# A change to a kernel

A Trainium2 kernel in raw Bass. Each change is traced through the code before it is run; then its result is given, and at the end why.

## The inputs

From the reference program:

~~~python
D_MODEL = 1024
BATCH = 1
SEQ = 256
DEPTH = 2
HEAD_DIM = 64
POOL_WINDOWS = (2, 4, 8, 16)
POOL_GROUPS = 4
POOL_GROUP_DIM = 64
POOL_WIDTH = POOL_GROUPS * POOL_GROUP_DIM
DIFF_HEADS = 4
DIFF_V_DIM = 2 * HEAD_DIM
DIFF_QK_WIDTH = DIFF_HEADS * 2 * HEAD_DIM
DIFF_WIDTH = DIFF_HEADS * DIFF_V_DIM
SB_HEADS = 4
SB_WIDTH = SB_HEADS * HEAD_DIM
FOX_HEADS = 4
FOX_WIDTH = FOX_HEADS * HEAD_DIM
N_BRANCHES = 4
BRANCH_WIDTHS = (POOL_WIDTH, DIFF_WIDTH, SB_WIDTH, FOX_WIDTH)
MIX_WIDTH = POOL_WIDTH + DIFF_WIDTH + SB_WIDTH + FOX_WIDTH
IN_SPLITS = (POOL_WIDTH,
             DIFF_QK_WIDTH, DIFF_QK_WIDTH, DIFF_WIDTH,
             SB_WIDTH, SB_WIDTH, SB_WIDTH,
             FOX_WIDTH, FOX_WIDTH, FOX_WIDTH, FOX_HEADS,
             N_BRANCHES * D_MODEL)
D_IN = sum(IN_SPLITS)
D_FF = -(-(8 * D_MODEL) // (3 * 256)) * 256
Q_BLOCK = 128
ROPE_THETA = 10000.0
NORM_EPS = 1e-6
kernel_name = 'hybrid_gated_parallel_mixers'
_drawn_inputs = setup_inputs
def setup_inputs(seed: int = 0) -> dict:
    key = jax.random.key(seed)
    ks = jax.random.split(key, 22)
    branch_row_scale = jnp.concatenate(
        [jnp.full((w,), w ** -0.5, jnp.float32) for w in BRANCH_WIDTHS])[:, None]
    return {
        'x': _normal(ks[0], (BATCH, SEQ, D_MODEL), 1.0),
        'attn_norm': 1.0 + _normal(ks[1], (DEPTH, D_MODEL), 0.02),
        'ffn_norm': 1.0 + _normal(ks[2], (DEPTH, D_MODEL), 0.02),
        'w_in': _normal(ks[3], (DEPTH, D_MODEL, D_IN), D_MODEL ** -0.5),
        'b_gate': _normal(ks[4], (DEPTH, N_BRANCHES, D_MODEL), 0.1),
        'b_forget': 3.0 + _normal(ks[5], (DEPTH, FOX_HEADS), 0.5),
        'pool_w': _normal(ks[6], (DEPTH, POOL_GROUPS, POOL_GROUP_DIM, POOL_GROUP_DIM), POOL_GROUP_DIM ** -0.5),
        'pool_scale': 1.0 + _normal(ks[7], (DEPTH, POOL_WIDTH), 0.02),
        'diff_q_norm': 1.0 + _normal(ks[8], (DEPTH, HEAD_DIM), 0.02),
        'diff_k_norm': 1.0 + _normal(ks[9], (DEPTH, HEAD_DIM), 0.02),
        'diff_subln': 1.0 + _normal(ks[10], (DEPTH, DIFF_V_DIM), 0.02),
        'lam_q1': _normal(ks[11], (DEPTH, HEAD_DIM), 0.1),
        'lam_k1': _normal(ks[12], (DEPTH, HEAD_DIM), 0.1),
        'lam_q2': _normal(ks[13], (DEPTH, HEAD_DIM), 0.1),
        'lam_k2': _normal(ks[14], (DEPTH, HEAD_DIM), 0.1),
        'fox_q_norm': 1.0 + _normal(ks[15], (DEPTH, HEAD_DIM), 0.02),
        'fox_k_norm': 1.0 + _normal(ks[16], (DEPTH, HEAD_DIM), 0.02),
        'w_branch': _normal(ks[17], (DEPTH, MIX_WIDTH, D_MODEL), 1.0) * branch_row_scale,
        'w_out': _normal(ks[18], (DEPTH, D_MODEL, D_MODEL), D_MODEL ** -0.5),
        'w_ffn_up': _normal(ks[19], (DEPTH, D_MODEL, 2 * D_FF), D_MODEL ** -0.5),
        'w_ffn_down': _normal(ks[20], (DEPTH, D_FF, D_MODEL), D_FF ** -0.5),
    }
def setup_inputs(seed=0):
    import zlib
    import numpy as np
    out = dict(_drawn_inputs(seed))
    spreads = {}
    factors = {'ffn_norm': 3.148,
     'pool_scale': 4.962,
     'diff_q_norm': 5.343,
     'diff_k_norm': 5.142,
     'diff_subln': 5.259,
     'lam_q1': 2.732,
     'lam_q2': 2.81,
     'lam_k2': 2.675,
     'fox_q_norm': 8.0,
     'fox_k_norm': 8.0}
    for name, (base, spread) in spreads.items():
        noise = np.random.default_rng([zlib.crc32(name.encode()), seed]).standard_normal(out[name].shape)
        drawn = base * np.exp(spread * noise) if base else spread * noise
        out[name] = __import__('jax').numpy.asarray(drawn.astype(out[name].dtype))
    for name, factor in factors.items():
        out[name] = (out[name] * factor).astype(out[name].dtype)
    return out
~~~

## The kernel

This version passes the check below. Parts that the changes do not touch are left out, as marked.

~~~python
import math
from contextlib import ExitStack
import numpy as np
import concourse.bass as bass
from concourse import mybir
F32 = mybir.dt.float32
F32R = mybir.dt.float32r
BF16 = mybir.dt.bfloat16
I32 = mybir.dt.int32
ALU = mybir.AluOpType
ACT = mybir.ActivationFunctionType
AX_X = mybir.AxisListType.X
P = 128
TT = 2
SEQ = TT * P
DEPTH = 2
D = 1024
KD = D // P
HD = 64
NC = 512
D_FF = 2816
KF = D_FF // P
# ... lines 23 to 25 left out
LINE = 2048
# ... lines 27 to 29 left out
ITEMS = [
# ... lines 31 to 42 left out
NPAIR = 5
for _p in range(NPAIR):
# ... lines 45 to 69 left out
UNITS = plan_units()
U = len(UNITS)
FIRST = {}
for _u, (_n, _k) in enumerate(UNITS):
    FIRST.setdefault(ITEMS[_n][0], _u)
LAST = {ITEMS[_n][0]: _u for _u, (_n, _k) in enumerate(UNITS)}
# ... lines 76 to 81 left out
AHEAD = 4
# ... lines 83 to 88 left out
def timetable(*entries):
    table = {}
    for slot, stage, *args in entries:
        table.setdefault(slot, []).append((stage, *args))
    return table
MIXING_PE = [
    (9, "tr_ss"), (14, "tr_qk", "dq"), (14, "sb_scores", 0), (18, "sb_sums", 0), (20, "sb_out", 0), (20, "sb_scores", 1),
    (23, "sb_sums", 1), (24, "tr_qk", "dk"), (25, "sb_out", 1), (25, "scores", "diff", 0), (30, "tr_probs", "diff", 0),
    (30, "scores", "diff", 1), (30, "pv", "diff", 0), (35, "cum"), (35, "scores", "diff", 2), (35, "tr_probs", "diff", 1),
    (37, "scores", "diff", 3), (37, "pv", "diff", 1), (39, "tr_probs", "diff", 2), (39, "tr_fox", "fq"), (39, "tr_fox", "fk"),
    (39, "pv", "diff", 2), (39, "tr_forget"), (42, "tr_probs", "diff", 3), (42, "scores", "fox", 0), (42, "pv", "diff", 3),
    (47, "tr_probs", "fox", 0), (47, "scores", "fox", 1), (47, "pool_a"), (47, "pv", "fox", 0), (50, "pool_b"),
# ... lines 101 to 109 stand in the diff
PE_MID = {0: [("tr_norm", "attn", 1, 0), ("tr_norm", "attn", 1, 1)],
          F0 - 4: [("tr_norm", "ffn", 0, 0)],
          F0: [("tr_norm", "ffn", 1, 0), ("tr_norm", "ffn", 1, 1)]}
PE_NEXT = ("tr_norm", "attn", 0, 0)
QK_BANKS = {"dq": "TO", "dk": "AB"}
def stage_parts(stage, *args):
    if stage == "tr_norm":
        which, t, b = args
# ... lines 118 to 124 left out
    if stage in ("cum", "pool_a", "pool_b", "tr_forget"):
        return [((stage,), "T")]
    if stage in ("sb_scores", "sb_sums"):
        return [((stage, args[0]), "AB")]
    if stage == "sb_out":
        return [((stage, args[0]), "O")]
    if stage == "scores":
        kind, h = args
        return [((stage, kind, h), "AB")]
    if stage == "tr_probs":
        return [((stage, *args), "T" if args[0] == "diff" else "TO")]
    if stage == "pv":
        return [((stage, *args), "O")]
    if stage == "tr_diff":
# ... lines 139 to 151 stand in the diff
    (14, "sb_split", 0), (15, "qk_evac", "dq"), (16, "sb_weights", 0), (19, "svfq"), (20, "sb_logs", 1), (21, "sb_split", 1),
    (21, "sb_evac", 0), (21, "fkfv"), (22, "sb_weights", 1), (24, "qk_evac", "dk"), (25, "sb_evac", 1), (25, "dv"),
    (27, "softmax", "diff", 0), (29, "probs_evac", "diff", 0), (30, "pf"), (30, "fox_forget"), (32, "softmax", "diff", 1),
# ... lines 155 to 159 left out
    (56, "diff_evac", 0), (56, "pv_evac", "fox", 1), (60, "sigmoid", 3, 0), (61, "sigmoid", 3, 1), (69, "merged_evac", 0),
    (72, "merged_evac", 1)]
MIXING_DVE = [
# ... lines 163 to 172 left out
    (57, "pv_evac", "fox", 1), (60, "gate", 7), (69, "merged_evac", 0), (71, "merged_evac", 1)]
def evacuations(mixing, *branches):
    norms = [(0, "residual", "down", 1, 1), (0, "gain", "attn", 1, 1),
             (0, "norm_evac", "attn", 0, 0), (0, "norm_evac", "attn", 0, 1), (0, "squares", "attn", 0),
             (1, "norm_evac", "attn", 1, 0), (1, "norm_evac", "attn", 1, 1), (1, "squares", "attn", 1)]
    ffn = [(F0 - 3, "residual", "out", 0, 0), (F0 - 3, "gain", "ffn", 0, 0),
           (F0 - 3, "residual", "out", 0, 1), (F0 - 3, "gain", "ffn", 0, 1),
           (F0 - 1, "residual", "out", 1, 0), (F0 - 1, "gain", "ffn", 1, 0),
           (F0 - 1, "norm_evac", "ffn", 0, 0),
# ... lines 182 to 191 stand in the diff
BRANCHES = [(LAST[("branch", _j, _n)] + 1, "branch", _j, _n) for _j in range(2) for _n in range(4)]
NORM_AHEAD = ("norm_evac", "attn", 0, 0)
ACT_ORDER = evacuations(MIXING_ACT)
DVE_ORDER = evacuations(MIXING_DVE, *BRANCHES)
# ... lines 196 to 214 left out
def constant_blocks():
    q = np.arange(P)
    key, col = q[:, None], q[None, :]
    blocks = {}
# ... lines 219 to 233 left out
    blocks["lam"] = np.tile(np.array(lam), (P, 1))
    blocks["one_minus_lam"] = np.tile(1.0 - np.array(lam), (P, 1))
    src, dst = np.arange(SEQ)[:, None], np.arange(SEQ)[None, :]
# ... lines 237 to 242 left out
def build(nc, x, attn_norm, ffn_norm, w_in, b_gate, w_branch, w_out, w_ffn_up, w_ffn_down, consts, params, turned_x, out):
# ... lines 244 to 250 left out
    with ExitStack() as ctx:
# ... lines 252 to 255 left out
        def signal(name, events, more=0):
            events = list(events)
            semaphore = ctx.enter_context(nc.semaphore(name))
            event_order[id(semaphore)] = {e: i + 1 for i, e in enumerate(events)}
            more_in_first[id(semaphore)] = more
            assert len(event_order[id(semaphore)]) == len(events)
            return semaphore
        def nth(semaphore, layer, event):
            order_in_layer = event_order[id(semaphore)]
            if layer == 0 and event in first_norm:
                return first_norm[event]
            return layer * len(order_in_layer) + order_in_layer[event] + more_in_first[id(semaphore)]
        def sem(name):
            return ctx.enter_context(nc.semaphore(name))
# ... lines 270 to 274 left out
        wide = sb("wide", [P, TT, 4 * D])
# ... lines 276 to 293 left out
        y_norm = {"attn": sb("y_attn", [P, TT]), "ffn": sb("y_ffn", [P, TT])}
# ... lines 295 to 325 left out
        aT = [sb("aT_hi", [P, KF, SEQ], F32R, ffn_area, LINE), sb("aT_lo", [P, KF, SEQ], F32R, ffn_area, LINE)]
# ... lines 327 to 329 left out
        XN, TA, TB, SQ = range(4)
        def xn(which, t):
            at, width = {"dq": (2048, 512), "dk": (0, 512), "fq": (512, 256), "fk": (768, 256), "fox": (512, 512)}[which]
            return wide[:, t, at:at + width]
        pool_u = [v_s[:, t, :] for t in range(TT)]
        pooledT = foxes["fq"][:, :, :]
        first_gain = wide[:, 0, 0:KD]
        first_x = wide[:, 0, KD:KD + KD * SEQ].rearrange("p (k q) -> p k q", k=KD)
        def hn(t):
            return wide[:, t, 0:D]
        gain_row = {"ffn": wide[:, 0, D:2 * D], "attn": wide[:, 1, D:2 * D]}
        def merged(t):
# ... lines 342 to 347 stand in the diff
            a, w = ccol[name]
            return con[:, a:a + w]
        bulk = ctx.enter_context(nc.psum_tensor("bulk", [P, 2, TT, NC], F32))
        bankAB = ctx.enter_context(nc.psum_tensor("bankAB", [P, 2, NC], F32))
        bankT = ctx.enter_context(nc.psum_tensor("bankT", [P, NC], F32))
        bankO = ctx.enter_context(nc.psum_tensor("bankO", [P, NC], F32))
        bank = {"A": bankAB[:, 0, :], "B": bankAB[:, 1, :], "T": bankT[:, :], "O": bankO[:, :]}
        y_attn, y_ffn = y_norm["attn"], y_norm["ffn"]
        def item_bank(layer, n, t):
            return bulk[:, (layer * NITEM + n) % 2, t, :]
        raw_loaded = [sem(f"raw_loaded{s}") for s in range(RAW)]
# ... lines 359 to 362 left out
        stage_done = signal("stage_done", STAGE_EVENTS, -2 * TT)
        lhs_hi = signal("lhs_hi", evac_events(ACT_ORDER), KD - 2 - 2 * TT)
        lhs_lo = signal("lhs_lo", evac_events(DVE_ORDER), KD - 2 * TT)
        warm_ready, bands_loaded = sem("warm_ready"), sem("bands_loaded")
        consts_loaded, params_loaded = sem("consts_loaded"), sem("params_loaded")
        x_loaded = [sem(f"x_loaded{t}") for t in range(TT)]
        turned_x_loaded = [sem(f"turned_x_loaded{e}") for e in range(KD // 2)]
        first_x_loaded, first_tile_hi = [sem(f"first_x_loaded{k}") for k in range(2)], sem("first_tile_hi")
        first_tile_loaded = [sem(f"first_tile_loaded{u}") for u in range(2)]
        first_tile_ready = sem("first_tile_ready")
        gain_loaded = {"attn": sem("attn_gain_loaded"), "ffn": sem("ffn_gain_loaded")}
        bias_loaded = [sem("bias_loaded0"), sem("bias_loaded1")]
        stored, last_sum = sem("stored"), sem("last_sum")
        all_but_last_done, last_columns_done = sem("all_but_last_done"), sem("last_columns_done")
        masks_ready, fills_ready = sem("masks_ready"), sem("fills_ready")
        act_step, vec_step, pool_step = sem("act_step"), sem("vec_step"), sem("pool_step")
# ... lines 379 to 417 left out
        sumsq = {w: signal(f"sumsq_{w}", [(t, j) for t in range(TT) for j in range(2)]) for w in ("attn", "ffn")}
        hn_ready = {w: signal(f"hn_ready_{w}", [(t, j) for t in range(TT) for j in range(2)], -2 * TT if w == "attn" else 0) for w in ("attn", "ffn")}
        y_ready = {w: signal(f"y_ready_{w}", ["y"]) for w in ("attn", "ffn")}
# ... lines 421 to 426 stand in the diff
            else:
                engine.wait_ge(unit_done, nth(unit_done, layer, LAST[name]))
        def released_by(name, t):
            return {
# ... lines 431 to 433 left out
                "out": (x_out, (t, name[1])), "down": (x_down, (t, name[1])),
                "ffg": (ff_gated, (name[1], t)), "ffu": (ff_ready, (name[1], t)), "fflast": (ff_ready, (NPAIR, t)),
# ... lines 436 to 438 left out
        def _(sp):
            filled = [0] * RAW
            def load_unit(g):
# ... lines 442 to 444 left out
                if g >= RAW:
                    sp.wait_ge(lo_ready, nth(lo_ready, *divmod(g - RAW, U)))
                rows = weights[matrix][layer, k * P:(k + 2) * P, :].rearrange("(k p) n -> p k n", p=P)
                at = 0
                for c0, w in columns:
                    sp.dma_start(raw[:, g % RAW, :, at:at + w], rows[:, :, c0:c0 + w]).then_inc(raw_loaded[g % RAW], 16)
                    at += w
                    filled[g % RAW] += 16
            def load_parameters(layer):
                sp.dma_start(parameters[:, :], params[layer]).then_inc(params_loaded, 16)
            def load_turned_x(e):
                part = slice(KD + e * 2 * SEQ, KD + (e + 1) * 2 * SEQ)
                sp.dma_start(wide[:, 0, part], turned_x[:, part]).then_inc(turned_x_loaded[e], 16)
            def load_x(t):
                sp.dma_start(x_sb[:, t, :], x[0, t * P:(t + 1) * P, :]).then_inc(x_loaded[t], 16)
            sp.dma_start(wide[:, 0, 0:KD + SEQ], turned_x[:, 0:KD + SEQ]).then_inc(first_x_loaded[0], 16)
            sp.dma_start(wide[:, 0, KD + SEQ:KD + 2 * SEQ], turned_x[:, KD + SEQ:KD + 2 * SEQ]).then_inc(first_x_loaded[1], 16)
            load_turned_x(1)
            tiles = w_in[0, 2 * P:4 * P, OFF["dq"]:OFF["dq"] + NC].rearrange("(k p) n -> k p n", p=P)
            sp.dma_start(raw[:, 1, 0, :], tiles[0]).then_inc(first_tile_loaded[1], 16)
            sp.dma_start(raw[:, 1, 1, :], tiles[1]).then_inc(raw_loaded[1], 16)
# ... lines 466 to 472 left out
            sp.wait_ge(fills_ready, 1)
            for layer in range(DEPTH):
                for u in range(U):
                    if u in BIAS_AT:
                        g = BIAS_AT.index(u)
                        if g >= 2:
                            sp.wait_ge(gate_ready, nth(gate_ready, layer, (g - 2, 1)))
                        elif layer:
                            sp.wait_ge(gate_ready, nth(gate_ready, layer - 1, (6 + g, 1)))
                        sp.dma_start(bias[:, g % 2, :], b_gate[layer, g // 2, (g % 2) * NC:(g % 2 + 1) * NC]
                                     .partition_broadcast(P)).then_inc(bias_loaded[g % 2], 16)
                    if u == O0 + 5:
                        sp.wait_ge(summed, nth(summed, layer, (1, 1)))
                        sp.dma_start(gain_row["ffn"], ffn_norm[layer].partition_broadcast(P)) \
                            .then_inc(gain_loaded["ffn"], 16)
                        if layer + 1 < DEPTH:
                            sp.dma_start(gain_row["attn"], attn_norm[layer + 1].partition_broadcast(P)) \
                                .then_inc(gain_loaded["attn"], 16)
                    if layer + 1 < DEPTH and u == F0 + 8:
                        sp.wait_ge(gated, nth(gated, layer, (1, 3, 1)))
# ... lines 493 to 498 stand in the diff
                                load_x(t)
                        if u == 3:
                            sp.dma_start(con[:, 0:first_band], consts[:, 0:first_band]).then_inc(consts_loaded, 16)
                        if u == 14:
                            sp.dma_start(con[:, first_band:ncol], consts[:, first_band:ncol]).then_inc(bands_loaded, 16)
                        if u == 4:
                            load_parameters(0)
            for t, j in ((0, 0), (0, 1), (1, 0)):
                half = slice(j * NC, (j + 1) * NC)
                sp.wait_ge(x_down, nth(x_down, DEPTH - 1, (t, j)))
                sp.dma_start(out[0, t * P:(t + 1) * P, half], x_sb[:, t, half]).then_inc(stored, 16)
            sp.wait_ge(last_sum, 1)
            sp.dma_start(out[0, P:SEQ, D - NC:D - NC // 2], x_sb[:, 1, D - NC:D - NC // 2]).then_inc(stored, 16)
            sp.wait_ge(stored, 16 * 5)
        @block.gpsimd
        def _(pool):
# ... lines 515 to 527 left out
            for layer in range(DEPTH):
                pool.wait_ge(params_loaded, 16 * (layer + 1))
                for i in range(2):
# ... lines 531 to 533 left out
                    last = pool.tensor_tensor(ropeB[:, i, :, half:HD], sin[:, :, half:HD], g[:, :, 0:half], ALU.mult)
                last = pool.tensor_scalar(gains[:, 2, :], gains[:, 2, :], HD ** -0.5, None, ALU.mult)
                last.then_inc(tables_ready, 1)
# ... lines 537 to 564 left out
                for t in range(TT):
                    last = pool.tensor_tensor(scratch(t, TB).rearrange("p (h d) -> p h d", h=4),
                                              o_d[:, t, :, :], o_d[:, t, :, :], ALU.mult)
                last.then_inc(o_sq, 1)
# ... lines 569 to 580 left out
        def _(act):
# ... lines 582 to 586 left out
            def split_hi(g):
# ... lines 588 to 591 left out
                if g >= RING:
                    act.wait_ge(unit_done, nth(unit_done, *divmod(g - RING, U)))
                act.activation(w_hi[:, g % RING, :, 0:width], raw[:, g % RAW, :, 0:width], ACT.Copy).then_inc(hi_ready, 1)
            def lhs_part(layer, event, dst, src, scale=None):
                ins = act.activation(dst, src, ACT.Copy) if scale is None else act.activation(dst, src, ACT.Copy, scale=scale)
                ins.then_inc(lhs_hi, 1)
# ... lines 598 to 607 left out
            def norm_evac(layer, which, t, b):
                act.wait_ge(stage_done, nth(stage_done, layer, ("tr_norm", which, t, b)))
# ... lines 610 to 624 left out
            def qk_norm(layer, which):
                if which == "dk":
                    act.wait_ge(stage_done, nth(stage_done, layer, ("tr_ss", 1)))
# ... lines 628 to 639 left out
            def qk_evac(layer, which):
                for t in range(TT):
                    act.wait_ge(stage_done, nth(stage_done, layer, ("tr_qk", which, t)))
# ... lines 643 to 645 left out
            def pool_evac_a(layer):
                act.wait_ge(stage_done, nth(stage_done, layer, ("pool_a",)))
                act.activation(pooledT, bank["T"].rearrange("p (n q) -> p n q", n=2), ACT.Copy).then_inc(pooled, 1)
            def pool_evac_b(layer):
                act.wait_ge(stage_done, nth(stage_done, layer, ("pool_b",)))
                for pr in range(2):
                    lhs_part(layer, ("pool", pr), oT[0][:, pr, :], bank["T"][:, pr * SEQ:(pr + 1) * SEQ], psc[:, pr:pr + 1])
            def ss(layer):
                act.wait_ge(y_ready["attn"], nth(y_ready["attn"], layer, "y"))
# ... lines 655 to 658 left out
            def ss_evac(layer):
                for t in range(TT):
                    act.wait_ge(stage_done, nth(stage_done, layer, ("tr_ss", t)))
# ... lines 662 to 674 left out
            def sb_logs(layer, pair):
                act.wait_ge(stage_done, nth(stage_done, layer, ("sb_scores", pair)))
# ... lines 677 to 684 left out
            def sb_weights(layer, pair):
                act.wait_ge(stage_done, nth(stage_done, layer, ("sb_sums", pair)))
                act.activation(sb1[:, :, :], bankAB[:, :, 0:384], ACT.Exp).then_inc(sb_w, 1)
            def sb_evac(layer, pair):
                act.wait_ge(stage_done, nth(stage_done, layer, ("sb_out", pair)))
# ... lines 690 to 695 left out
            def fox_evac(layer, which):
                act.wait_ge(stage_done, nth(stage_done, layer, ("tr_fox", which)))
                src = bank[{"fq": "A", "fk": "B"}[which]].rearrange("p (h q) -> p h q", h=2)
                act.activation(qT[which][0][:, 0:2, :], src, ACT.Copy).then_inc(qkT_hi, 1)
            def forget_evac(layer):
                act.wait_ge(stage_done, nth(stage_done, layer, ("tr_forget",)))
                act.activation(forgetsT["fq"], bank["T"][:, 0:SEQ], ACT.Copy)
                act.activation(forgetsT["fk"], bank["T"][:, SEQ:2 * SEQ], ACT.Copy).then_inc(forgetsT_ready, 1)
            def softmax(layer, kind, h):
# ... lines 705 to 707 left out
                for b, m in (("A", 0), ("B", 1)):
                    act.activation(expd[:, m, 0:256], bank[b][:, 0:256], ACT.Exp, bias=nmx[:, m:m + 1],
                                   accum_out=den[:, m:m + 1])
                    last = act.activation(expd[:, m, 256:384], bank[b][:, 256:384], ACT.Exp, bias=nmx[:, 2 + m:3 + m],
                                          accum_out=den[:, 2 + m:3 + m])
                last.then_inc(exped, 1)
            def probs_evac(layer, kind, h):
                act.wait_ge(stage_done, nth(stage_done, layer, ("tr_probs", kind, h)))
# ... lines 716 to 719 left out
            def pv_evac(layer, kind, h):
                if kind == "fox":
                    act.wait_ge(stage_done, nth(stage_done, layer, ("pv", kind, h)))
                    lhs_part(layer, ("fox", h), oT[0][:, 8 + h, :], bank["O"][:, 0:SEQ])
            def diff_evac(layer, t):
                act.wait_ge(stage_done, nth(stage_done, layer, ("tr_diff", t)))
# ... lines 726 to 731 left out
            def merged_evac(layer, j):
                for t in range(TT):
                    act.wait_ge(stage_done, nth(stage_done, layer, ("tr_merged", j, t)))
                    lhs_part(layer, ("merged", j, t), hT[0][:, 4 * j:4 * j + 4, t * P:(t + 1) * P],
                             bank[("AB", "TO")[j][t]].rearrange("p (k q) -> p k q", k=4))
            def ff_gate(layer, p):
                item, width = (("ffg", p), NC) if p < NPAIR else ("fflast", 256)
                if p == 0:
                    act.wait_ge(y_ready["ffn"], nth(y_ready["ffn"], layer, "y"))
                for t in range(TT):
                    wait_item(act, layer, item, t)
                    if p >= 2:
                        act.wait_ge(ff_ready, nth(ff_ready, layer, (p - 2, t)))
# ... lines 745 to 755 stand in the diff
                          qk_norm=qk_norm, lambda_sums=lambda_sums, lambdas=nothing, pf=pf, sb_split=sb_split, maxima=nothing,
                          sb_mask=nothing, fox_norm=nothing,
                          fox_forget=fox_forget, qk_evac=qk_evac, cum_evac=nothing, pool_evac_a=pool_evac_a,
                          pool_evac_b=pool_evac_b, ss=ss, ss_evac=ss_evac, sb_logs=sb_logs, svfq=svfq,
# ... lines 760 to 766 stand in the diff
            act.dma_start(raw[:, 0, 0, :], w_in[0, 0:P, OFF["dq"]:OFF["dq"] + NC]).then_inc(first_tile_loaded[0], 16)
            act.dma_start(raw[:, 0, 1, :], w_in[0, P:2 * P, OFF["dq"]:OFF["dq"] + NC]).then_inc(raw_loaded[0], 16)
            act.preload_act_table_set("natural_log_exp_and_others")
            for u in range(2):
# ... lines 771 to 798 left out
            act.dma_start(out[0, P:SEQ, D - NC // 2:D], x_sb[:, 1, D - NC // 2:D]).then_inc(stored, 16)
        @block.vector
        def _(vec):
# ... lines 802 to 811 left out
            def lhs_rest(layer, event, dst, src, high, scale=None):
                vec.wait_ge(lhs_hi, nth(lhs_hi, layer, event))
                if scale is None:
                    ins = vec.tensor_tensor(dst, src, high.bitcast(F32), ALU.subtract)
                else:
                    ins = vec.scalar_tensor_tensor(out=dst, in0=src, scalar=scale, in1=high.bitcast(F32),
                                                   op0=ALU.mult, op1=ALU.subtract)
                ins.then_inc(lhs_lo, 1)
# ... lines 820 to 833 left out
            def mean_square(which, layer, n):
# ... lines 835 to 837 left out
                vec.tensor_scalar(m_[:, n:n + TT], m_[:, n:n + TT], 1.0 / D, EPS, ALU.mult, ALU.add).then_inc(vec_step, 1)
                vec.wait_ge(vec_step, count_step())
            def residual(layer, which, t, j):
# ... lines 841 to 846 left out
            def gain(layer, which, t, j):
# ... lines 848 to 854 left out
                vec.wait_ge(gain_loaded[which], 16 * (layer + (which == "ffn")))
                vec.tensor_tensor(hn(t)[:, half], x_sb[:, t, half], gain_row[which][:, half], ALU.mult) \
                    .then_inc(hn_ready[which], 1)
            def norm_ffn(layer):
                mean_square("ffn", layer, 0)
                rsqrt(TT)
                vec.tensor_copy(y_ffn[:, :], y_[:, 0:TT]).then_inc(y_ready["ffn"], 1)
                vec.wait_ge(y_ready["ffn"], nth(y_ready["ffn"], layer, "y"))
# ... lines 863 to 866 left out
            def head_sums(layer, which):
                for t in range(TT):
                    vec.wait_ge(squares, nth(squares, layer, ("fk" if which == "fox" else which, t)))
                    last = vec.reduce_sum(m_[:, t * 8:(t + 1) * 8], scratch(t, SQ).rearrange("p (h d) -> p h d", d=HD), AX_X)
                last.then_inc(vec_step, 1)
# ... lines 872 to 878 left out
            def head_norm(layer, which):
# ... lines 880 to 882 left out
                for t in range(TT):
                    m = m_[:, t * heads:(t + 1) * heads]
                    last = vec.tensor_scalar(m, m, 1.0 / HD, eps_heads[:, t:t + 1], ALU.mult, ALU.add)
                last.then_inc(vec_step, 1)
# ... lines 887 to 893 left out
                if which == "dq":
                    vec.tensor_copy(y_attn[:, :], y_[:, n:n + TT]).then_inc(y_ready["attn"], 1)
# ... lines 896 to 927 left out
            def cum_evac(layer):
                vec.wait_ge(stage_done, nth(stage_done, layer, ("cum",)))
# ... lines 930 to 973 left out
            def maxima(layer, kind, h):
                vec.wait_ge(stage_done, nth(stage_done, layer, ("scores", kind, h)))
# ... lines 976 to 980 left out
            def softmax(layer, kind, h):
                vec.wait_ge(exped, nth(exped, layer, (kind, h)))
                if (kind, h) != jobs[0]:
                    before = jobs[jobs.index((kind, h)) - 1]
                    vec.wait_ge(stage_done, nth(stage_done, layer, ("tr_probs", *before)))
# ... lines 986 to 988 left out
                if kind == "diff":
# ... lines 990 to 997 left out
                    last = vec.scalar_tensor_tensor(out=probs_diff[:, 256:384], in0=expd[:, 1, 256:384], scalar=r[:, 3:4],
                                                    in1=probs_diff[:, 256:384], op0=ALU.mult, op1=ALU.add)
                else:
                    for i in range(2):
                        vec.tensor_scalar(probs_of["fox"][i][:, 0:256], expd[:, i, 0:256], r[:, i:i + 1], None, ALU.mult)
                        last = vec.tensor_scalar(probs_of["fox"][i][:, 256:384], expd[:, i, 256:384],
                                                 r[:, 2 + i:3 + i], None, ALU.mult)
                last.then_inc(probs_ready, 1)
            def pv_evac(layer, kind, h):
                if kind == "diff":
                    vec.wait_ge(stage_done, nth(stage_done, layer, ("pv", kind, h)))
# ... lines 1009 to 1012 left out
            def diff_norm(layer):
# ... lines 1014 to 1021 left out
                for t in range(TT):
                    last = vec.tensor_tensor(o_d[:, t, :, :], o_d[:, t, :, :],
                                             y_[:, 4 * t:4 * t + 4].unsqueeze(2).broadcast_to([P, 4, P]), ALU.mult)
                last.then_inc(o_normed, 1)
# ... lines 1026 to 1043 left out
            def merged_evac(layer, j):
# ... lines 1045 to 1048 left out
            def ff_gate(layer, p):
                item, width = (("ffg", p), NC) if p < NPAIR else ("fflast", 256)
# ... lines 1051 to 1053 left out
                    vec.scalar_tensor_tensor(out=s, in0=item_bank(layer, ITEM_AT[item], t)[:, 0:width], scalar=y_ffn[:, t:t + 1],
                                             in1=s, op0=ALU.mult, op1=ALU.mult).then_inc(ff_gated, 1)
            def ff_up(layer, p):
                item, c0, width = (("ffu", p), 0, NC) if p < NPAIR else ("fflast", 256, 256)
# ... lines 1058 to 1075 stand in the diff
                          qk_norm=qk_norm, lambda_sums=lambda_sums, lambdas=lambdas, pf=pf_items, sb_split=sb_split, maxima=maxima,
                          fox_forget=fox_forget, qk_evac=qk_evac, cum_evac=cum_evac, pool_evac_a=nothing,
                          pool_evac_b=pool_evac_b, ss=nothing, ss_evac=ss_evac, sb_logs=nothing, svfq=nothing,
                          sb_mask=sb_mask, fox_norm=fox_norm,
# ... lines 1080 to 1086 stand in the diff
                    vec.wait_ge(first_tile_hi, k + 1)
                else:
                    vec.wait_ge(lhs_hi, k - 1)
                vec.scalar_tensor_tensor(out=hT[1][:, k, :], in0=first_x[:, k, :], scalar=first_gain[:, k:k + 1],
                                         in1=hT[0][:, k, :].bitcast(F32), op0=ALU.mult, op1=ALU.subtract).then_inc(lhs_lo, 1)
# ... lines 1092 to 1100 left out
            for g in range(DEPTH * U):
# ... lines 1102 to 1104 left out
                if g == MASKS_AT:
                    for i, name in enumerate(("ident", "causal", "strict_neg")):
                        vec.tensor_copy(masks[:, i, :], c(name))
                    for i, name in enumerate(("minus_from", "minus_ones")):
                        last = vec.tensor_copy(sums[:, i, :], c(name))
                    last.then_inc(masks_ready, 1)
# ... lines 1111 to 1122 left out
            vec.tensor_tensor(xs, item_bank(DEPTH - 1, ITEM_AT[("down", 1)], 1), xs, ALU.add).then_inc(vec_step, 1)
# ... lines 1124 to 1129 left out
        def _(pe):
            identity = c("ident")
            last_read = {b: None for b in "ABTO"}
            def take(banks, *freed):
                for b in banks:
                    if last_read[b] is not None:
                        sig, layer, event = last_read[b]
                        pe.wait_ge(sig, nth(sig, layer, event))
                    last_read[b] = freed
# ... lines 1139 to 1148 left out
            def tr_norm(layer, which, t, b):
# ... lines 1150 to 1154 left out
                ins.then_inc(stage_done, 1)
            def tr_qk(layer, which):
                for t in range(TT):
# ... lines 1158 to 1162 left out
                    ins.then_inc(stage_done, 1)
            def tr_fox(layer, which):
# ... lines 1165 to 1171 left out
                ins.then_inc(stage_done, 1)
            def tr_forget(layer):
# ... lines 1174 to 1179 left out
                ins.then_inc(stage_done, 1)
            def tr_ss(layer):
                for t in range(TT):
# ... lines 1183 to 1186 left out
                    ins.then_inc(stage_done, 1)
            def cum(layer):
                pe.wait_ge(forget_out, nth(forget_out, layer, "softplus"))
                take("T", forget_out, layer, "aug")
                sp = fg[:, 4, :]
                pe.matmul(bank["T"][:, 0:8], c("minus_upto"), sp, start=True, stop=False, skip_group_check=True)
                ins = pe.matmul(bank["T"][:, 4:8], c("minus_ones"), sp[:, 0:4], start=False, stop=True, skip_group_check=True)
                ins.then_inc(stage_done, 1)
            def pool_a(layer):
# ... lines 1196 to 1205 left out
                ins.then_inc(stage_done, 1)
            def pool_b(layer):
# ... lines 1208 to 1212 left out
                ins.then_inc(stage_done, 1)
            def sb_scores(layer, pair):
# ... lines 1215 to 1227 left out
                ins.then_inc(stage_done, 1)
            def sb_sums(layer, pair):
                pe.wait_ge(sb_lo, nth(sb_lo, layer, pair))
                for i in range(2):
                    b = bank["AB"[i]]
                    for part in softplus:
                        sp = part[:, i, :]
# ... lines 1235 to 1237 left out
                ins.then_inc(stage_done, 1)
            def sb_out(layer, pair):
# ... lines 1240 to 1248 left out
                ins.then_inc(stage_done, 1)
            def scores(layer, kind, h):
# ... lines 1251 to 1275 left out
                ins.then_inc(stage_done, 1)
            def tr_probs(layer, kind, h):
# ... lines 1278 to 1283 left out
                ins.then_inc(stage_done, 1)
            def pv(layer, kind, h):
# ... lines 1286 to 1303 left out
                ins.then_inc(stage_done, 1)
            def tr_diff(layer, t):
                pe.wait_ge(o_normed, nth(o_normed, layer, "normed"))
                take("TO"[t], lhs_lo, layer, ("diff", t))
                for h in range(4):
                    ins = pe.transpose(bank["TO"[t]][:, h * P:(h + 1) * P], o_d[:, t, h, :], identity)
                ins.then_inc(stage_done, 1)
            def tr_merged(layer, j):
                for t in range(TT):
                    pe.wait_ge(merged_ready, nth(merged_ready, layer, (j, t)))
                    name = ("AB", "TO")[j][t]
                    take(name, lhs_lo, layer, ("merged", j, t))
# ... lines 1316 to 1333 stand in the diff
                    event = (("pool", k) if k < 2 else ("diff", t) if k < 6 else ("sb", k - 6) if k < 8 else ("fox", k - 8))
                    return oT, event
                if kind == "down":
                    return aT, ("act", k // 4, t)
                if kind == "out":
                    return hT, ("merged", k // 4, t)
                which = "ffn" if kind in ("ffg", "ffu", "fflast") else "attn"
# ... lines 1341 to 1346 left out
            def wait_low(layer, event):
                if nth(lhs_lo, layer, event) > reached["low"]:
                    reached["low"] = nth(lhs_lo, layer, event)
                    pe.wait_ge(lhs_lo, nth(lhs_lo, layer, event))
            def multiply(g, tiles, high=True, low=True):
# ... lines 1352 to 1358 left out
                for i in range(2):
                    k = k0 + i
                    whi, wlo = w_hi[:, g % RING, i, 0:width], w_lo[:, g % RING, i, 0:width]
                    for t in tiles:
                        operand, event = lhs_of(name, k, t)
                        hi, lo = (part[:, k, t * P:(t + 1) * P] for part in operand)
                        dst = item_bank(layer, n, t)[:, 0:width]
# ... lines 1366 to 1384 left out
            def first_unit(u):
# ... lines 1386 to 1397 left out
                def low(k):
                    pe.wait_ge(lhs_lo, k + 1)
# ... lines 1400 to 1409 left out
                last = u == KD // 2 - 1
# ... lines 1411 to 1451 left out
            last = DEPTH * U - 1
            k0 = UNITS[U - 1][1]
            for q in range(2):
                columns = slice(q * NC // 2, (q + 1) * NC // 2)
                take("AB"[q], lhs_lo, DEPTH - 1, ("act", NPAIR, 1))
                dst = bank["AB"[q]][:, 0:NC // 2]
# ... lines 1458 to 1478 left out
def turned_input(inputs):
    x = np.asarray(inputs["x"], dtype=np.float32)[0]
    gain = np.asarray(inputs["attn_norm"], dtype=np.float32)[0].reshape(KD, P).T
    tiles = x.T.reshape(KD, P, SEQ).transpose(1, 0, 2).reshape(P, KD * SEQ)
    return np.ascontiguousarray(np.concatenate([gain, tiles], axis=1))
def kernel(**inputs):
# ... lines 1485 to 1487 left out
    arrays, args = {}, []
    for name in _INS:
        a = np.ascontiguousarray(inputs[name])
        arrays[f"in_{name}_dram"] = a
        args.append(nc.dram_tensor(f"in_{name}_dram", a.shape, mybir.dt.from_np(a.dtype), kind="ExternalInput").ap())
    consts = np.concatenate(list(constant_blocks().values()), axis=1)
    arrays["consts_dram"] = consts
    args.append(nc.dram_tensor("consts_dram", consts.shape, F32, kind="ExternalInput").ap())
    arrays["params_dram"] = parameter_block(inputs)
    args.append(nc.dram_tensor("params_dram", arrays["params_dram"].shape, F32, kind="ExternalInput").ap())
    arrays["turned_x_dram"] = turned_input(inputs)
    args.append(nc.dram_tensor("turned_x_dram", arrays["turned_x_dram"].shape, F32, kind="ExternalInput").ap())
    args.append(nc.dram_tensor("out_dram", (1, SEQ, D), F32, kind="ExternalOutput").ap())
# ... lines 1501 to 1503 left out
~~~

## The check

Each version is built for the chip and then run in the instruction-level simulator with its race detector on. The run must end, and the outputs must be finite and agree with the reference within bounds. A version can fail by a data race, a semaphore race, a deadlock, NaN or inf, wrong values, a read of memory that it has not written, or a refusal by the build. The simulator fills memory that was never written with NaN and refuses most reads of bytes that still belong to an earlier tile.

## Change 1, to the kernel above

~~~diff
--- before.py
+++ after.py
@@ -101,9 +101,6 @@
     (52, "tr_probs", "fox", 1), (54, "tr_diff", 1), (56, "tr_diff", 0), (56, "pv", "fox", 1), (68, "tr_merged", 0),
     (73, "tr_merged", 1)]
 _PE = [(0, "tr_norm", "attn", 0, 1)] + MIXING_PE + [(F0, "tr_norm", "ffn", 0, 1)]
-for _p in range(NPAIR):
-    _PE += [(FIRST[("ffu", _p)] + 6, "tr_act", _p)]
-_PE += [(LAST["fflast"] + 3, "tr_act", NPAIR)]
 _PE.sort(key=lambda e: e[0])
 PE_TIMETABLE = timetable(*_PE)
 BIAS_AT = [G0 + 1 + 4 * g for g in range(8)]
@@ -139,13 +136,16 @@
         return [((stage, args[0]), "TO"[args[0]])]
     if stage == "tr_merged":
         return [((stage, args[0], t), ("AB", "TO")[args[0]][t]) for t in range(TT)]
-    if stage == "tr_act":
-        return [((stage, args[0], t), ("AB", "TO")[args[0] % 2][t]) for t in range(TT)]
     raise ValueError(stage)
 STAGE_EVENTS = [e for e, _ in stage_parts(*PE_NEXT)]
 for _u in range(U):
     for _s in PE_TIMETABLE.get(_u, []) + PE_MID.get(_u, []):
         STAGE_EVENTS += [e for e, _ in stage_parts(*_s)]
+QUAD = 32
+NQUAD = P // QUAD
+FF_BLOCKS = [4] * NPAIR + [2]
+FF_DONE = [FIRST[("ffu", _p)] + 4 for _p in range(NPAIR)] + [LAST["fflast"] + 1]
+SPREAD_AT = {_u + 5 + _a: (_p, _a) for _p, _u in enumerate(FF_DONE) for _a in range(NQUAD)}
 EARLY = [name for g, size in GROUPS.items() for name, last in LAST.items() if g <= last < g + size]
 MIXING_ACT = [
     (4, "qk_norm", "dq"), (8, "ss"), (10, "ss_evac"), (11, "lambda_sums"), (14, "qk_norm", "dk"), (14, "sb_logs", 0),
@@ -182,10 +182,11 @@
            (F0, "residual", "out", 1, 1), (F0, "gain", "ffn", 1, 1), (F0, "norm_evac", "ffn", 0, 1), (F0, "squares", "ffn", 0),
            (F0 + 1, "norm_evac", "ffn", 1, 0), (F0 + 1, "norm_evac", "ffn", 1, 1), (F0 + 1, "squares", "ffn", 1), (F0 + 2, "norm_ffn")]
     for p in range(NPAIR):
-        ffn += [(FIRST[("ffu", p)], "ff_gate", p), (FIRST[("ffu", p)] + 4, "ff_up", p), (FIRST[("ffu", p)] + 6, "act_evac", p)]
-    ffn += [(LAST["fflast"] + 1, "ff_gate", NPAIR), (LAST["fflast"] + 1, "ff_up", NPAIR),
-            (LAST["fflast"] + 3, "act_evac", NPAIR),
-            (U - 3, "residual", "down", 0, 0), (U - 3, "gain", "attn", 0, 0),
+        ffn += [(FIRST[("ffu", p)], "ff_gate", p)]
+    ffn += [(FF_DONE[NPAIR], "ff_gate", NPAIR)]
+    for p, u in enumerate(FF_DONE):
+        ffn += [(u, "ff_up", p), (u + 1, "act_turn", p), (u + 7, "act_evac", p)]
+    ffn += [(U - 3, "residual", "down", 0, 0), (U - 3, "gain", "attn", 0, 0),
             (U - 3, "residual", "down", 0, 1), (U - 3, "gain", "attn", 0, 1),
             (U - 1, "residual", "down", 1, 0), (U - 1, "gain", "attn", 1, 0)]
     return sorted(norms + mixing + list(branches) + ffn, key=lambda e: e[0])
@@ -342,6 +343,12 @@
             return wide[:, t, 0:D]
         def ff_tmp(t, p, width):
             return wide[:, t, 2048 + 1024 * (p % 2):2048 + 1024 * (p % 2) + width]
+        turned_act = wide[:, 0, 0:D].rearrange("p (b t k q) -> p b t k q", b=NQUAD, t=TT, k=4)
+        spread_act = wide[:, 1, 0:D].rearrange("p (a t k q) -> p a t k q", a=NQUAD, t=TT, k=4)
+        def spread_columns(p, t):
+            return spread_act[:, :, t, 0:FF_BLOCKS[p], :].rearrange("p a k q -> p k a q")
+        def act_columns(part, p, t):
+            return part[:, 4 * p:4 * p + FF_BLOCKS[p], t * P:(t + 1) * P].rearrange("p k (a q) -> p k a q", a=NQUAD)
         def ff_act(t, p, width):
             return wide[:, t, 2560 + 1024 * (p % 2):2560 + 1024 * (p % 2) + width]
         def c(name):
@@ -421,6 +428,8 @@
         ff_sig = signal("ff_sig", [(p, t) for p in range(NPAIR + 1) for t in range(TT)])
         ff_gated = signal("ff_gated", [(p, t) for p in range(NPAIR + 1) for t in range(TT)])
         ff_ready = signal("ff_ready", [(p, t) for p in range(NPAIR + 1) for t in range(TT)])
+        act_turned = signal("act_turned", range(NPAIR + 1))
+        act_spread = sem("act_spread")
         def wait_item(engine, layer, name, t):
             if t == 0 and name in EARLY:
                 engine.wait_ge(early_done, nth(early_done, layer, name))
@@ -493,6 +502,13 @@
                         load_parameters(layer + 1)
                     if layer * U + u + RAW < DEPTH * U:
                         load_unit(layer * U + u + RAW)
+                    if u in SPREAD_AT:
+                        p, a = SPREAD_AT[u]
+                        sp.wait_ge(act_turned, nth(act_turned, layer, p))
+                        for b in range(NQUAD):
+                            blocks = FF_BLOCKS[p]
+                            sp.dma_start(spread_act[b * QUAD:(b + 1) * QUAD, a, :, 0:blocks, :],
+                                         turned_act[a * QUAD:(a + 1) * QUAD, b, :, 0:blocks, :]).then_inc(act_spread, 16)
                     if layer == 0:
                         if u == 2:
                             for t in range(TT):
@@ -745,11 +761,9 @@
                     act.activation(ff_tmp(t, p, width), item_bank(layer, ITEM_AT[item], t)[:, 0:width],
                                    ACT.Sigmoid, scale=y_ffn[:, t:t + 1]).then_inc(ff_sig, 1)
             def act_evac(layer, p):
-                blocks = 4 if p < NPAIR else 2
-                for t in range(TT):
-                    act.wait_ge(stage_done, nth(stage_done, layer, ("tr_act", p, t)))
-                    lhs_part(layer, ("act", p, t), aT[0][:, 4 * p:4 * p + blocks, t * P:(t + 1) * P],
-                             bank[("AB", "TO")[p % 2][t]][:, 0:blocks * P].rearrange("p (k q) -> p k q", k=blocks))
+                act.wait_ge(act_spread, 16 * NQUAD * NQUAD * (layer * (NPAIR + 1) + p + 1))
+                for t in range(TT):
+                    lhs_part(layer, ("act", p, t), act_columns(aT[0], p, t), spread_columns(p, t))
             def nothing(*_):
                 pass
             stages = dict(residual=nothing, gain=nothing, squares=row_squares, norm_ffn=nothing, norm_evac=norm_evac,
@@ -760,7 +774,7 @@
                           sb_weights=sb_weights, sb_evac=sb_evac, forget_evac=forget_evac, fox_evac=fox_evac, fkfv=fkfv, dv=dv,
                           softmax=softmax, probs_evac=probs_evac, pv_evac=pv_evac, diff_norm=nothing,
                           diff_evac=diff_evac, gate=nothing, sigmoid=sigmoid, branch=nothing,
-                          merged_evac=merged_evac, ff_gate=ff_gate, ff_up=nothing, act_evac=act_evac)
+                          merged_evac=merged_evac, ff_gate=ff_gate, ff_up=nothing, act_turn=nothing, act_evac=act_evac)
             def first_hi(k):
                 act.wait_ge(turned_x_loaded[k // 2], 16)
                 act.activation(hT[0][:, k, :], first_x[:, k, :], ACT.Copy, scale=first_gain[:, k:k + 1]).then_inc(lhs_hi, 1)
@@ -1058,18 +1072,19 @@
                 for t in range(TT):
                     wait_item(vec, layer, item, t)
                     vec.wait_ge(ff_gated, nth(ff_gated, layer, (p, t)))
-                    if p >= 2:
-                        vec.wait_ge(stage_done, nth(stage_done, layer, ("tr_act", p - 2, t)))
                     vec.scalar_tensor_tensor(out=ff_act(t, p, width), in0=item_bank(layer, ITEM_AT[item], t)[:, c0:c0 + width],
                                              scalar=y_ffn[:, t:t + 1], in1=ff_tmp(t, p, width), op0=ALU.mult,
                                              op1=ALU.mult).then_inc(ff_ready, 1)
+            def act_turn(layer, p):
+                vec.wait_ge(ff_ready, nth(ff_ready, layer, (p, 1)))
+                blocks = FF_BLOCKS[p]
+                for t in range(TT):
+                    last = vec.transpose(turned_act[:, :, t, 0:blocks, :].rearrange("p b k q -> p k b q"),
+                                         ff_act(t, p, blocks * P).rearrange("p (k b q) -> p k b q", b=NQUAD, q=QUAD))
+                last.then_inc(act_turned, 1)
             def act_evac(layer, p):
-                blocks = 4 if p < NPAIR else 2
-                for t in range(TT):
-                    dst = slice(4 * p, 4 * p + blocks)
-                    lhs_rest(layer, ("act", p, t), aT[1][:, dst, t * P:(t + 1) * P],
-                             bank[("AB", "TO")[p % 2][t]][:, 0:blocks * P].rearrange("p (k q) -> p k q", k=blocks),
-                             aT[0][:, dst, t * P:(t + 1) * P])
+                for t in range(TT):
+                    lhs_rest(layer, ("act", p, t), act_columns(aT[1], p, t), spread_columns(p, t), act_columns(aT[0], p, t))
             def nothing(*_):
                 pass
             stages = dict(qk_sums=qk_sums, row_mean=row_mean, residual=residual, gain=gain, squares=nothing, norm_ffn=norm_ffn, norm_evac=norm_evac,
@@ -1080,7 +1095,7 @@
                           sb_weights=nothing, sb_evac=sb_evac, forget_evac=nothing, fox_evac=fox_evac, fkfv=nothing, dv=nothing,
                           softmax=softmax, probs_evac=nothing, pv_evac=pv_evac, diff_norm=diff_norm,
                           diff_evac=diff_evac, gate=gate, sigmoid=nothing, branch=branch,
-                          merged_evac=merged_evac, ff_gate=ff_gate, ff_up=ff_up, act_evac=act_evac)
+                          merged_evac=merged_evac, ff_gate=ff_gate, ff_up=ff_up, act_turn=act_turn, act_evac=act_evac)
             vec.memset(warm[:, :], 0.0).then_inc(warm_ready, 1)
             def first_lo(k):
                 if k < 2:
@@ -1316,18 +1331,9 @@
                     for k in range(4):
                         ins = pe.transpose(bank[name][:, k * P:(k + 1) * P], merged(t)[:, (4 * j + k) * P:(4 * j + k + 1) * P], identity)
                     ins.then_inc(stage_done, 1)
-            def tr_act(layer, p):
-                blocks = 4 if p < NPAIR else 2
-                for t in range(TT):
-                    pe.wait_ge(ff_ready, nth(ff_ready, layer, (p, t)))
-                    name = ("AB", "TO")[p % 2][t]
-                    take(name, lhs_lo, layer, ("act", p, t))
-                    for k in range(blocks):
-                        ins = pe.transpose(bank[name][:, k * P:(k + 1) * P], ff_act(t, p, blocks * P)[:, k * P:(k + 1) * P], identity)
-                    ins.then_inc(stage_done, 1)
             stages = dict(tr_norm=tr_norm, tr_qk=tr_qk, tr_fox=tr_fox, tr_forget=tr_forget, tr_ss=tr_ss, cum=cum, pool_a=pool_a, pool_b=pool_b,
                           sb_scores=sb_scores, sb_sums=sb_sums, sb_out=sb_out, scores=scores, tr_probs=tr_probs, pv=pv,
-                          tr_diff=tr_diff, tr_merged=tr_merged, tr_act=tr_act)
+                          tr_diff=tr_diff, tr_merged=tr_merged)
             def lhs_of(name, k, t):
                 kind = name if isinstance(name, str) else name[0]
                 if kind == "branch":
~~~

### Trace

1. Hunks in order.
 - The timetable loses `tr_act`, and `stage_parts` loses its banks.
 - New names: `QUAD`, `NQUAD`, `FF_BLOCKS`, `FF_DONE`, `SPREAD_AT`.
 - In `evacuations`, `ff_up` goes at `u`, `act_turn` at `u + 1`, `act_evac` at `u + 7`, for each `u` of `FF_DONE`.
 - New views are `turned_act` on `wide[:, 0, 0:D]` and `spread_act` on `wide[:, 1, 0:D]`, with two column helpers.
 - New semaphores are `act_turned` and `act_spread`.
 - The SP queue gets four DMAs per `SPREAD_AT` slot.
 - ACT `act_evac` reads `spread_act` instead of PSUM.
 - DVE `ff_up` loses its wait on `tr_act`, `act_turn` is new, and `act_evac` reads `spread_act`.
 - PE loses `tr_act`.

2. Shapes. `turned_act` holds b=4, t=2, k=4, q=32, which is 1024 elements, exactly D. `spread_act` is the same size with a in place of b. For p=5, `FF_BLOCKS` is 2, so k runs over 0..1. Input and output of `vec.transpose` are both [128, blocks, 4, 32] in SBUF. The Trainium skill gives the DVE transpose as independent 32x32 blocks, SBUF to SBUF. It does not say whether fp32 or a strided output is taken, so a small doubt about the build remains.

3. Is the permutation right? Take token a*32+r and feature k*128+b*32+q. After the block transpose the value is in `turned_act` at partition a*32+q, position (b, t, k, r). The DMA moves partitions a*32.. at block b to partitions b*32.. at block a, giving partition b*32+q, position (a, t, k, r). `act_columns` splits the tokens of `aT` as `(a q)`, so the value lands at `aT[b*32+q, 4p+k, t*128+a*32+r]`. That is the full transpose, and partitions step only through dim 0 in the DMA.

4. Semaphore totals. Each p has 4 slots of 4 DMAs, each adding 16: 256. The wait is `16 * NQUAD * NQUAD * (layer * (NPAIR + 1) + p + 1)`: 256 for the first, 1280 for p=4 of layer 0, 1536 for p=5, 3072 at the end. The totals match if every slot of `SPREAD_AT` survives as a separate key.

5. Slots. An item over D has 8 k-tiles at two per unit, so 4 units. Let f = `FIRST[("ffu", 4)]`. With the pairs in order, `FF_DONE[3]` = f-4 and `FF_DONE[4]` = f+4. The item list itself is left out; the name `fflast` and its last place in `ff_ready` put it after `ffu` 4, at units f+4..f+7. Then `FF_DONE[5]` = `LAST["fflast"] + 1` = f+8. So the spacing is 8 between pairs but only 4 between the last pair and `fflast`. Spread slots for p=4 are f+9..f+12 and for p=5 are f+13..f+16, so no key collides and step 4 stands.

6. Can ACT at slot u+7 wait for SP's slot u+8 for ever? SP at iteration u+8 first does `load_unit`, which waits for `lo_ready` of unit u+8. The split loops of ACT and DVE are left out. `AHEAD = 4` suggests that splits up to u+10 precede the stages of slot u+7, in which case SP can advance. The printed lines do not prove this, so it stays a moderate doubt.

7. Earlier contents of the two regions. They are `hn(0)` and `hn(1)`. PE's `tr_norm` reads them before the ffu matmuls, and DVE reaches `act_turn(0)` only after `wait_item` on ffu 0 and `ff_gated`. The next writer is `gain` at U-3. `down` has 22 k-tiles, 11 units per half, so with it last U = f+30 and U-3 = f+27. That is after `act_evac(5)` at f+15, after `lhs_hi`, and behind `lhs_lo` through PE's `down` units, for which `residual` waits before it. Both ends are ordered.

8. The removed `tr_act` wait in `ff_up` for p >= 2 protected `ff_act` of p-2. Its reader is now `act_turn(p-2)` on DVE itself, at slot `FF_DONE[p-2]` + 1, before `FF_DONE[p]`; `ff_up` of p waits for `ff_gated` of p, which DVE's `ff_gate` raises after that slot. For p=5 the reader is p=3 at f-3, before f+8. `act_turn` waits for `ff_ready` (p, 1), so its own read of fresh data has a semaphore.

9. Reuse of `turned_act`, pairs 0 to 1. The readers are the DMAs of p=0. The next writer, `act_turn(1)`, waits only on `ff_ready`. In DVE order, however, `act_evac(0)` at u+7 precedes `act_turn(1)` at u+9. That evac calls `lhs_rest`, which waits for `lhs_hi`, which ACT raises only after `act_spread` reaches 256. All 16 DMAs are then complete. A middle trip, 2 to 3, has the same spacing of 8 and the same chain.

10. Last trip, p=4 to p=5. DVE slots are `ff_up(4)` f+4, `act_turn(4)` f+5, `ff_up(5)` f+8, `act_turn(5)` f+9, `act_evac(4)` f+11. The turn for 5 now comes before the evac of 4, so the chain of step 9 is absent. `act_turn(5)` waits for `ff_ready` (5, 1), which follows from PE's fflast, ACT's sigmoid and DVE's gate. Could that imply the DMAs of p=4? ACT's `act_evac(4)`, the only wait on their 1280, is at f+11, after its `ff_gate(5)` at f+8. PE's units through f+7 use `hT`, not `act` 4. No path leads from completion of those DMAs to this transpose.

11. Could the split waits supply an order? With `AHEAD = 4`, the splits before `act_turn(5)` need only raw loads that SP issues before the spread DMAs of p=4. The Trainium skill says DMAs on one queue are not ordered in completion and that only the full semaphore count shows it. The a=3 DMAs of p=4 are issued in SP iteration f+12, close to or after the transpose. Both touch `wide[:, 0, 0:D]`: p=4 reads all four b and k 0..3, p=5 writes k 0..1 of each. The conflict is real.

12. The same reversal hits `spread_act`. The DMAs of p=5 at f+13 wait for `act_turned` of 5 only, which no longer implies that ACT and DVE finished reading p=4. Those DMAs also raise `act_spread` without waiting for the earlier ones, so ACT's wait for 1280 may be met partly by increments of p=5. This is a semaphore fault too, but it arises after the transpose write of step 10.

13. Weighing. First met in layer 0 is the DVE transpose of p=5 overwriting `turned_act` while the spread DMAs of p=4 are not ordered before it. The race on `spread_act` and the ambiguous count follow. Wrong values may result but need bad timing, whereas the race detector needs only the missing order. Smaller risks are a refusal of the transpose and a hang if the splits do not run ahead. The forecast is a data race.

Verdict before the run: it fails with a data race (chance of passing: 12 in 100).

### Result

The version failed with a data race.

~~~text
RaceCondition: Single-core race (core 0)
WRITE(wide) without proper synchronization with prior op READ(wide) that updates act_spread to 1040, but this WRITE only waited on act_spread >= 1024. The prior op is SDMA packets on HWDGE queue of SP (qSPDynamicHW) engines 0,1,2,3,4,5,6,7,8,9,10,11,12,13,14,15 (#223 on engine 0).
Prior Instruction I-425 :  SP DMACopy wait:S[act_turned]>=5 out=[dt.float32@wide_set+4096:[[8192, 32], [1, 256]]] in=[dt.float32@wide_set:[[8192, 32], [1, 256]]] queue=qSPDynamicHW mode=Copy oob_is_err=True cce_op=AluOpType.bypass single_packet=False ant_dge_precooked=False  update:S[act_spread]+=16
Current Instruction I-3317 : DVE StreamTranspose wait:S[ff_ready]>=12 out=[dt.float32@wide_set:[[8192, 128], [32, 2], [256, 4], [1, 32]]] in=[dt.float32@wide_set+3584:[[8192, 128], [1, 256]]] 
~~~

## Trying a fix

Step 10 found this race. `I-425` waits for `act_turned` >= 5 and brings `act_spread` to 1040, so it is the first DMA of p=4. `I-3317`, waiting for `ff_ready` >= 12, is the transpose of p=5; DVE is covered only to 1024, the total of p=3. `act_turn` 5 must follow `act_evac` 4; that also orders the spreads of step 12.

~~~diff
--- before.py
+++ after.py
@@ -146,5 +146,6 @@
 FF_BLOCKS = [4] * NPAIR + [2]
 FF_DONE = [FIRST[("ffu", _p)] + 4 for _p in range(NPAIR)] + [LAST["fflast"] + 1]
-SPREAD_AT = {_u + 5 + _a: (_p, _a) for _p, _u in enumerate(FF_DONE) for _a in range(NQUAD)}
+FF_TURN = FF_DONE[:NPAIR] + [FF_DONE[NPAIR - 1] + 6]
+SPREAD_AT = {_u + 5 + _a: (_p, _a) for _p, _u in enumerate(FF_TURN) for _a in range(NQUAD)}
 EARLY = [name for g, size in GROUPS.items() for name, last in LAST.items() if g <= last < g + size]
 MIXING_ACT = [
@@ -185,6 +186,6 @@
         ffn += [(FIRST[("ffu", p)], "ff_gate", p)]
     ffn += [(FF_DONE[NPAIR], "ff_gate", NPAIR)]
-    for p, u in enumerate(FF_DONE):
-        ffn += [(u, "ff_up", p), (u + 1, "act_turn", p), (u + 7, "act_evac", p)]
+    for p, u in enumerate(FF_TURN):
+        ffn += [(FF_DONE[p], "ff_up", p), (u + 1, "act_turn", p), (u + 7, "act_evac", p)]
     ffn += [(U - 3, "residual", "down", 0, 0), (U - 3, "gain", "attn", 0, 0),
             (U - 3, "residual", "down", 0, 1), (U - 3, "gain", "attn", 0, 1),
~~~

`act_evac` 4 and `act_turn` 5 now share slot f+11, and the stable sort keeps the evacuation first. DVE therefore passes `lhs_hi`, behind ACT's wait for 1280, before it overwrites `turned_act`; `act_turned` 6 then holds back the last spreads. Counts stay the same. The spreads move to f+15..f+18 and `act_evac` 5 to f+17, so a hang through the left-out ring of split weights, or through unit grouping, is the main risk. Chance of passing: 80 in 100.

The patched version passed the check.

The pass confirms that `act_turn` 5 behind `act_evac` 4 supplies the missing order, and that the later slots bring no hang; the patched version was not run on a chip. It is a cure: the staging areas are reused only after DVE has passed its evacuation. It gives up the overlap of the tail's turn with pair 4's spread, and keeps the rest of the change. No other place needs mending.

## Why change 1 failed

An engine's write over what a DMA on the SP queue reads must be ordered behind that DMA's completion, here the full count of `act_spread`, by the writer's own wait or by a chain through another engine that waited. The race detector enforces this, and it agrees with the Trainium skill's DMA page, which names the completion semaphore as the ordering that a kernel author has. The printed lines give a chip no other order either, so pair 4's activations could be overwritten before they are copied (not run).

Before the change, `tr_act` alternated between banks `AB` and `TO`, and its `take` waited for the signal that each bank's earlier user had registered, which between two `tr_act` stages is `lhs_lo`, whatever the slots.

The trace in hindsight. The forecast was right, and step 10 decided it.

Steps 5 and 10 rested on left-out lines for the slots of `fflast`, and step 6 on the unprinted split loops.

The pass of the patched version settles two doubts. The build takes the strided fp32 transpose of step 2. The hang of step 6 does not occur, with the distances unchanged: evacuation at turn + 6, last DMA slot at turn + 7.

Step 12's second fault, on `spread_act` and its count, was not reported and is likely. The patched version does not have it: turn 5 follows evacuation 4 on DVE, and pair 5's DMAs wait for that turn.

To carry over. When a PSUM round trip is replaced by DMAs through one single-buffered staging area, list the queue slots of each writer and of the stage that waits for the DMAs, and check the shortest gap between items, here the last pair to the tail, not only the regular one.
